# A change to a kernel

A Trainium2 kernel in raw Bass. Each change is traced through the code before it is run; then its result is given, and at the end why.

## The inputs

From the reference program:

~~~python
D_MODEL = 1024
BATCH = 1
SEQ = 1024
DEPTH = 1
DEC_BATCH = 8
DEC_SEQ = 1
PAST_LEN = 8192
PAGE_SIZE = 128
MIX_WIDTH = D_MODEL
LRU_WIDTH = (3 * MIX_WIDTH) // 8
LRU_HEADS = 6
LRU_HEAD_DIM = LRU_WIDTH // LRU_HEADS
CONV_WIDTH = 4
LRU_C = 8.0
MLSTM_WIDTH = (3 * MIX_WIDTH) // 8
MLSTM_HEADS = 4
MLSTM_HEAD_DIM = MLSTM_WIDTH // MLSTM_HEADS
MLSTM_CHUNK = 128
POOL_WIDTH = MIX_WIDTH - LRU_WIDTH - MLSTM_WIDTH
POOL_WINDOWS = (2, 4, 8, 16)
POOL_GROUPS = 4
POOL_GROUP_DIM = POOL_WIDTH // POOL_GROUPS
POOL_BUF = 15
D_FF = 4 * D_MODEL
EPS = 1e-6
IN_COLS = 2 * LRU_WIDTH + 4 * MLSTM_WIDTH + 2 * MLSTM_HEADS + POOL_WIDTH
kernel_name = "hybrid_rglru_mlstm_pool_decode_step"
~~~

The reference program's inputs, by name, type and shape:

~~~text
x_prompt: float32 [1, 1024, 1024]
x_sample: float32 [8, 1, 1024]
state_lru_h: float32 [1, 8, 384]
state_lru_conv: float32 [1, 8, 3, 384]
state_mlstm_C: float32 [1, 8, 4, 96, 96]
state_mlstm_n: float32 [1, 8, 4, 96]
state_mlstm_m: float32 [1, 8, 4]
state_pool: float32 [1, 8, 15, 256]
c_prompt: float32 [1, 1024]
c_sample: float32 [8, 1024]
norm1_g: float32 [1, 1024]
norm2_g: float32 [1, 1024]
w_ada: float32 [1, 1024, 6144]
b_ada: float32 [1, 6144]
w_in: float32 [1, 1024, 2568]
conv_w: float32 [1, 4, 384]
conv_b: float32 [1, 384]
lru_wa: float32 [1, 6, 64, 64]
lru_ba: float32 [1, 6, 64]
lru_wx: float32 [1, 6, 64, 64]
lru_bx: float32 [1, 6, 64]
lru_lam: float32 [1, 384]
mlstm_bi: float32 [1, 4]
mlstm_bf: float32 [1, 4]
mlstm_norm_g: float32 [1, 4, 96]
pool_w: float32 [1, 4, 64, 64]
pool_scale: float32 [1, 4, 64]
w_out: float32 [1, 1024, 1024]
w_ff1: float32 [1, 1024, 4096]
w_ff2: float32 [1, 4096, 1024]
final_g: float32 [1024]
~~~

## The kernel

This version passes the check below. Parts that the changes do not touch are left out, as marked.

~~~python
from contextlib import ExitStack
import numpy as np
import concourse.bass as bass
from concourse import mybir
ALU = mybir.AluOpType
ACT = mybir.ActivationFunctionType
AX_X = mybir.AxisListType.X
F32 = mybir.dt.float32
F32R = mybir.dt.float32r
P = 128
D = 1024
SEQ = 1024
DEC = 8
TOK = SEQ + DEC
CH = TOK // 3
NCH = 3
LAST = CH - DEC
KT = D // P
LRU_T = 3
ML_T = 3
POOL_T = 2
HEADS, HD = 4, 96
HV = HD + 1
CONV = 4
WINS = (2, 4, 8, 16)
HALVES = ((0, 64), (64, 128))
PBUF = 15
EPS = 1e-6
LC = 128
NLC = SEQ // LC
ROWS = HEADS * (NLC + 1)
VCOLS = HEADS * HD + 2 * HEADS
FF_BLOCKS = 4
FF_T = 4
FF_PARTS = KT // FF_T * FF_BLOCKS
HALF = FF_T * P
NADA = 6 * KT
AH = KT // 2
NPAIR = NADA // 2
ADA_START = (0, 4, 1, 5, 2, 6, 3, 7)
ADA_EARLY = [("ADA", i, h) for i in ADA_START for h in range(2)]
N_MIX = 2 * LRU_T + 3 * ML_T + POOL_T
N_KQO = LRU_T + 3 * ML_T
N_OUT = KT
OUT_USES = 2 * KT
RAW = 4
FUS = 4
NEG_BIG = -3.0e38
SUM_AT = (0, LC, CH - LC)
POOL_FIN = 2
# ... lines 51 to 59 stand in the diff
for _n, _w in (("g1", KT), ("g2", KT), ("gf", KT), ("b_ada", NADA), ("conv_w", LRU_T * CONV), ("conv_b", LRU_T),
               ("ba", LRU_T), ("bx", LRU_T), ("lam", LRU_T), ("pool_scale", POOL_T), ("inv_win", POOL_T),
               ("ml_g", ML_T), ("fix", POOL_T * PBUF), ("h0", LRU_T * DEC)):
    _COLS[_n] = (_at, _at + _w)
    _at += _w
NCOLS = _at
UNIT_KIND = [("k", 0), ("k", 1)] + [("xr", t) for t in range(3)] + [("k", 2)] + [("q", t) for t in range(3)] + \
            [("o", t) for t in range(3)] + [("u", t) for t in range(2)] + [("gr", t) for t in range(3)]
KQO = ("k", "q", "o")
IN_FIRST = {"xr": 0, "k": 3, "q": 6, "o": 9, "u": 12, "gr": 14}
# ... lines 70 to 101 stand in the diff
D:1:2 ADM:9 ADA:10:0 G1 ADA:10:1
D:2:0 ADT:10 R:16
D:2:1 ADM:10 R:18 G2
D:2:2 R:20 W:4 G3 ADA:11:0 R:19 R:21
D:3:0 ADA:11:1 G4
D:3:1 R:23 ADT:11 LRUC:0
D:3:2 ADM:11 W:5 ADA:12:0
D:4:0 R:22 ADA:12:1 LRUG:0 R:24 LRUA:0
D:4:1 LRUM:0
D:4:2 R:26 W:6
D:5:0 ADT:12 ADM:12 ADA:13:0 ADA:13:1 R:25 LRUC:1
D:5:1
D:5:2 ADT:13 R:27 ADM:13 ADA:14:0 LRUG:1 ADA:14:1
D:6:0 R:29 W:7 ADT:14 LRUA:1 R:28 R:30 ADM:14
D:6:1 LRUM:1
D:6:2 R:32 ADA:15:0
D:7:0
D:7:1 W:8 ADA:15:1 LRUC:2 R:31
D:7:2 ADT:15 LRUG:2 LRUA:2
D:8:0 R:33 ADM:15 ADA:16:0 W:9
D:8:1 R:35
D:8:2 R:34 ADA:16:1 R:36 W:10 LD:0 SMA TS TSD ADT:16 LRUM:2
D:9:0
D:9:1 R:38 R:37 LD:1 ADM:16 EX:0 ADA:17:0 S:0 SX:0 ADA:17:1 W:11 AB:0 R:39
D:9:2 ADT:17 U:0 NU:0 HN:0 CN:0 ADM:17 HM:0 EX:1 ADA:18:0 SMK S:1 SX:1 SMB:0
D:10:0 LD:2
D:10:1 LD:3 AB:1 NU:1 ADA:18:1 U:1 CN:1 HN:1
D:10:2 HM:1 R:41 R:40 LD:4 EX:2 W:12
D:11:0 SMB:1 S:2 SX:2 AB:2 NU:2 ADT:18 U:2 CN:2 ADM:18 HN:2 R:42
D:11:1 SMB:2 HM:2 R:44 EX:3 ADA:19:0 S:3 SX:3
D:11:2 SMB:3 AB:3 ADA:19:1 W:13 LDO:0 R:43 NU:3
D:12:0 ADT:19 U:3 HN:3 HM:3 R:45 CN:3 ADM:19 LD:5 ADA:20:0 EX:4 R:47
D:12:1 S:4 SX:4 ADA:20:1 Y:0 R:46 SMC AB:4 NU:4
D:12:2 R:48 U:4 ADT:20 HN:4 W:14 YD:0 R:50 HM:4 LD:6
D:13:0 Y:1 ADM:20 CN:4 ADA:21:0 EX:5 YD:1 R:49
D:13:1 S:5 ADA:21:1 POOLV:0 YS POOLS:0 POOLD:0 SX:5 W:15 YSD AB:5 NU:5 HN:5 HM:5
D:13:2 ADT:21 R:51 U:5 CN:5
D:14:0 Y:2 ADM:21 EX:6 YD:2
D:14:1 ADA:22:0 S:6 SX:6 R:53 AB:6 ADA:22:1 Y:3 POOLV:1
D:14:2 POOL:0:0 POOLS:1 NU:6 YD:3 R:52 POOLY:0:0 POOL:0:1 ADT:22 POOLY:0:1 HN:6 LD:7 POOL:0:2 POOLD:1 POOLY:0:2 ADM:22
    HM:6
D:15:0 U:6 Y:4 POOL:1:0 R:54 CN:6 POOLY:1:0 ADA:23:0 EX:7 POOL:1:1 W:16 R:56 YD:4
D:15:1 POOLY:1:1 S:7 SX:7 POOL:1:2 POOLY:1:2 ADA:23:1 R:55
D:15:2 Y:5 YD:5 AB:7 NU:7 ADT:23 HN:7
D:16:0 R:57 HM:7 Y:6 U:7 YD:6 CN:7 ADM:23
D:16:1 Y:7 W:17 YD:7
D:16:2
"""
def plan_mix():
    raws = [k for k in ADA_EARLY if k not in SPARE_PIECES]
    pairs = [i for i in range(NPAIR) if i not in ADA_START]
    early, pairs = pairs[:2], pairs[2:]
    early = [("ADA", i, h) for i in early for h in range(2)]
    raws += early
    for u in range(3, N_MIX):
        raws += [("W", u)] + [("ADA", pairs[u - 3], h) for h in range(2)]
    assert len(pairs) == N_MIX - 3
    out = []
    for word in MIX_ORDER.split():
        name, *args = word.split(":")
        out.append((name, *(int(a) for a in args)))
    return out, raws, ADA_EARLY + early
AUX = ["X0", "X1", "X2", "X3", "X4"]
def dense_use(u, c):
    return ((2 * c + u) % NCH, (2 * c + u) // NCH) if u < 2 else (c, u)
def bank_uses(plan):
    count = {b: 0 for b in AUX}
    use = {}
    def add(key, bank):
        use[key] = (bank, count[bank])
# ... lines 172 to 179 stand in the diff
            add(("ADA", s[1]), "X3" if s[1] in ADA_START[::2] else "X4")
        elif k == "ADT":
            add(s, "X1" if s[1] in ADA_START else "X4" if s[1] == NPAIR - 1 else "X3")
        elif k in ("G1", "G2", "G3", "G4", "Y", "YS"):
            add(s, "X3")
        elif k == "TS":
            for w in range(2):
                add(("TS", w), ("X3", "X4")[w])
        elif k == "LRUG":
            for g in range(2):
                for c in range(NCH):
                    add((*s, g, c), ("X0", "X1", "X2")[c])
        elif k == "S":
            add(("S", s[1]), "X0")
            add(("KT", s[1]), "X3")
        elif k == "AB":
            add(("A", s[1]), "X1")
            add(("B", s[1]), "X2")
        elif k == "U":
            add(s, "X0")
        elif k == "POOL":
            add(s, ("X1", "X2")[s[2] % 2])
    for n in (2, 3):
        for c in range(NCH):
            add(("NORM", n, c), ("X0", "X1", "X2")[c])
    add(("FIRST",), "X3")
    for c in range(NCH):
        add(("SUM", c), "X4")
    add(("NORM", 3, NCH), "X4")
    return use
class Rise:
    def __init__(self, sem):
        self.sem, self.base, self.off = sem, 0, 0
    @property
    def at(self):
        return self.base + self.off
    def enter(self, i, per):
        self.before, self.per = self.at, per
        self.base, self.off = self.before + i * per, 0
# ... lines 219 to 223 left out
def plan_pieces(plan):
    out = []
    for s in plan:
        if s[0] == "N":
# ... lines 228 to 237 left out
def build(nc, I, O):
# ... lines 239 to 241 left out
    full_at = {k: n for n, (k, _) in enumerate(pieces)}
    target = dict(pieces)
    P_MIX = len(pieces)
    P_CHUNK = [max(n for n, (_, w) in enumerate(pieces) if w[0] in ("Y", "Y3") and w[2] < (c + 1) * CH) + 1 for c in range(NCH)]
# ... lines 246 to 248 left out
    raw_seq += [("W", u) for u in range(N_MIX, N_MIX + RAW)]
# ... lines 250 to 256 left out
    OUT_LAST = {v: k for k, (v, _, _) in enumerate(OUT_STEPS)}
# ... lines 258 to 261 left out
    with ExitStack() as ctx:
# ... lines 263 to 327 left out
        SQ, SS = at("SQ", [P, 2, CH], rN), at("SS", [P, TOK], rN + 2 * CH * 4)
# ... lines 329 to 340 left out
        COLS, IDN, ONE = new("COLS", [P, NCOLS]), new("IDN", [P, P]), new("ONE", [P, P])
# ... lines 342 to 362 left out
        CS, TC = at("CS", [P, VH, HD], slot[11]), at("TC", [P, VH // 4, HD], slot[11] + VH * HD * 4)
        small = [slot[14] + 3 * HEADS * HD * 4 + i * HD * 4 for i in range(8)]
        K128, Q128 = at("K128", [P, HD], small[0]), at("Q128", [P, HD], small[1])
        V24, H24, S128 = at("V24", [P, VH], small[7]), at("H24", [P, VH], small[7] + 96), at("S128", [P, 4], small[7] + 192)
        K32, Q32, N32, H32, T32 = (at(n, [DEC * HEADS, HD], small[2 + i]) for i, n in enumerate(("K32", "Q32", "N32", "H32", "T32")))
        S32, D32 = at("S32", [DEC * HEADS, 4], small[7] + 224), at("D32", [DEC * HEADS, 8], small[7] + 256)
        assert top[0] <= nc.sbuf_usable_end, (top[0], nc.sbuf_usable_end)
        DB = [ctx.enter_context(nc.psum_tensor(f"D{c}", [P, 512], F32)) for c in range(NCH)]
        XB = {n: ctx.enter_context(nc.psum_tensor(n, [P, 512], F32)) for n in AUX}
        def dram(name, shape):
            return nc.dram_tensor(name, shape, F32).ap()
        k_d, q_d, o_d = (dram(n, [ML_T * P, SEQ]) for n in ("k_d", "q_d", "o_d"))
        v_d = dram("v_d", [NLC, P, HEADS * HV])
        sv_d, sk_d, sq_d, sh_d, sy_d = (dram(n, [DEC, HEADS * HD]) for n in ("sv_d", "sk_d", "sq_d", "sh_d", "sy_d"))
        nm_d, dec_d, sr_d = dram("nm_d", [ROWS, LC]), dram("dec_d", [ROWS, 1]), dram("sr_d", [DEC, HEADS, 4])
        def col(name, k=0, n=1, p0=0, p1=P):
            a = _COLS[name][0] + k
            return COLS[p0:p1, a:a + n]
        def heads(ap):
            return ap.rearrange("p (h d) -> p h d", h=HEADS)
        def colh(k, c):
            return COL[:, k, :].rearrange("p (h c) -> p h c", c=NLC + 1)[:, :, c]
        def wide(ap, n):
            return ap.unsqueeze(2).to_broadcast([ap.shape[0], ap.shape[1], n])
        def over(ap, n):
            return ap.unsqueeze(1).to_broadcast([ap.shape[0], n, ap.shape[1]])
        def tile(t, i, a, b):
            if isinstance(i, int):
                return t[:, i, a:b]
            return t[:, bass.ds(i, 1), a:b].rearrange("p a n -> p (a n)")
        def sem(name):
            return ctx.enter_context(nc.semaphore(name))
        d_full = [sem(f"dense{c}_full") for c in range(NCH)]
        d_free = [sem(f"dense{c}_free") for c in range(NCH)]
        x_full = {b: sem(f"{b}_full") for b in AUX}
        x_free = {b: sem(f"{b}_free") for b in AUX}
        raw_in = [sem(f"raw{r}_in") for r in range(RAW)]
        spare_in = [sem(f"spare{r}_in") for r in range(SPARE)]
        w_hi_ready, w_lo_ready = sem("w_hi_ready"), sem("w_lo_ready")
# ... lines 402 to 408 stand in the diff
        act_step, dve_step = sem("act_step"), sem("dve_step")
        ld_x = [sem(f"ld_x{c}") for c in range(NCH)]
        pool_step = sem("pool_step")
        u_kept, u_small = sem("u_kept"), sem("u_small")
        ada_half = sem("ada_half")
        win_lower = [sem(f"windows{j}_lower") for j in range(POOL_T)]
        win_upper, win_joined = sem("windows0_upper"), [sem(f"windows{j}_joined") for j in range(POOL_T)]
        ld_idn, sel_ready = sem("ld_idn"), sem("sel_ready")
        ld_cols, ld_small, ld_c, ld_wv = sem("ld_cols"), sem("ld_small"), sem("ld_c"), sem("ld_wv")
        ld_w = [sem(f"ld_w{u}") for u in range(N_EARLY_W)]
        ld_xres = [sem(f"ld_xres{m}") for m in range(KT)]
        ones_ready, sig_c, c_ready = sem("ones_ready"), sem("sig_c"), sem("c_ready")
        wv_hi, wv_lo = sem("wv_hi"), sem("wv_lo")
        v_ready, v8_ready, v8_stored = sem("v_ready"), sem("v8_ready"), sem("v8_stored")
        v_stored = [sem(f"v_stored{b}") for b in range(2)]
        st_stored = [sem(f"st_stored{b}") for b in range(2)]
        ga, gv = sem("gate_rows_act"), sem("gate_rows_dve")
        nm_ready, nm_stored, int_ready, dec_stored, ld_dec = (sem(n) for n in (
            "nm_ready", "nm_stored", "int_ready", "dec_stored", "ld_dec"))
        la, lv = sem("lam_act"), sem("lam_dve")
        xc_ready, ah_ready, m2_ready, mult_ready, h_ready = (sem(n) for n in (
            "xc_ready", "ah_ready", "m2_ready", "mult_ready", "h_ready"))
        ts_stored, u_diff = sem("ts_stored"), [sem(f"u{j}_diff") for j in range(POOL_T)]
        ld_kqv = [sem(f"ld_kqv{b}") for b in range(2)]
        ld_nm, ld_o, ld_mask = sem("ld_nm"), sem("ld_o"), sem("ld_mask")
        ex_ready, ex_exp, cn_ready = sem("ex_ready"), sem("ex_exp"), sem("cn_ready")
        z_ready, z_root, hm_ready = sem("z_ready"), sem("z_root"), sem("hm_ready")
        sma_t, sma_e, sr_stored = sem("sma_t"), sem("sma_e"), sem("sr_stored")
        ld_st, ld_s, ld_bdl = sem("ld_state"), sem("ld_s"), sem("ld_bdl")
        smb_h, h_stored, ld_h32 = sem("smb_h"), sem("h_stored"), sem("ld_h32")
        smc_z, smc_root, smc_y, y_stored, ld_y8 = (sem(n) for n in ("smc_z", "smc_root", "smc_y", "y_stored", "ld_y8"))
        inv_done = sem("inv_done")
        diag_ready, inv_kept, scaled = sem("diag_ready"), sem("inv_kept"), sem("scaled")
        fin_pool = sem("fin_pool")
        ring_hi, ring_lo, sums_ready = sem("ring_hi"), sem("ring_lo"), sem("sums_ready")
        seven_full = {b: sem(f"{b}_seven_full") for b in AUX}
        seven_free = {b: sem(f"{b}_seven_free") for b in AUX}
        sums_kept = sem("sums_kept")
        f_hi, f_lo, f_sums = sem("f_hi"), sem("f_lo"), sem("f_sums")
# ... lines 448 to 451 left out
        LAST_KQ = max(u for u, (kind, _) in enumerate(UNIT_KIND) if kind in ("k", "q"))
        def st_count(u, b):
            return sum((NCH if v == LAST_KQ else 1) for v, (kind, _) in enumerate(UNIT_KIND[:u]) if v % 2 == b and kind in KQO)
# ... lines 455 to 462 left out
        def raw_slot(u):
            return raw_at[("W", u)] % RAW
# ... lines 465 to 471 left out
        def load_raw(e, n):
# ... lines 473 to 475 left out
            else:
                u = key[1]
                e.dma_start(RAWW[:, n % RAW, :], I["W"][in_unit(u)]).then_inc(raw_in[n % RAW], 16)
        def used(e, key):
            if key[0] == "W":
# ... lines 481 to 487 left out
        def mod_ready(e):
            b, n = use[("ADT", NPAIR - 1)]
            e.wait_ge(x_free[b], n + 1)
        def bank(key):
            return XB[use[key][0]]
        def wait_full(e, key):
            b, n = use[key]
            e.wait_ge(x_full[b], n + 1)
# ... lines 496 to 507 left out
        SEVEN_A, SEVEN_B, SEVEN_C = ("X0", "X2"), ("X3", "X4"), "X1"
# ... lines 509 to 606 left out
        SECOND_A, SECOND_B = (DB[2], DB[0], XB["X0"], XB["X3"]), (XB["X1"], DB[1], XB["X2"], XB["X4"])
# ... lines 608 to 641 left out
        def _(sp):
# ... lines 643 to 651 left out
            for n, key in enumerate(sp_raws):
# ... lines 653 to 661 left out
                for what in SP_AFTER.get(n, ()):
                    if what == "wv":
                        sp.dma_start(WV_raw[:], I["wv"]).then_inc(ld_wv, 16)
                    elif what[0] == "x":
                        load_x(int(what[1]))
                    else:
                        u = int(what[1])
                        sp.dma_start(WR[u][:], I["W"][in_unit(u)]).then_inc(ld_w[u], 16)
# ... lines 670 to 783 left out
            for u in range(N_MIX + RAW, U_FF):
                r = (u + R0) % RAW
                sp.wait_ge(w_lo_ready, u - RAW + 1)
                sp.dma_start(RAWW[:, r, :], I["W"][N_MIX + (u - N_MIX) % KT]).then_inc(raw_in[r], 16)
# ... lines 788 to 800 left out
            def load_mlp(b, i):
# ... lines 802 to 804 left out
                if i < FF_T:
                    sp.dma_start(RAWW[:, r, :], I["W"][at_w + k + i]).then_inc(raw_in[r], 16)
                elif 0 < b < FF_PARTS - 1:
                    m, h = {4: (1, 0), 5: (1, 1), 6: (0, 0), 7: (0, 1)}[i]
                    m += at_w + KT
                    sp.dma_start(RAWW[:, r, :].rearrange("p (e n) -> p e n", e=PAIRS),
                                 I["W"][m:at_w + 2 * KT:2, :, (k + 2 * h) * P:(k + 2 * h + 2) * P].rearrange("e p n -> p e n")
                                 ).then_inc(raw_in[r], 16)
                else:
                    m = at_w + KT + 2 * (i - FF_T)
                    sp.dma_start(RAWW[:, r, :].rearrange("p (e n) -> p e n", e=2),
                                 I["W"][m:m + 2, :, k * P:(k + FF_T) * P].rearrange("e p n -> p e n")).then_inc(raw_in[r], 16)
# ... lines 817 to 894 left out
        def _(pool):
# ... lines 896 to 908 left out
            def add_square(n, c, s, square=None):
                pool.wait_ge(sq_ready, (n if square is None else square) + (N_SQ + 1))
                nc.gpsimd.tensor_tensor(SS[:, c * CH:(c + 1) * CH], SS[:, c * CH:(c + 1) * CH], SQ[:, s, :],
                                        ALU.add).then_inc(ss_done, 1)
                pool.wait_ge(ss_done, n + 1)
            nc.gpsimd.memset(SS[:], 0.0).then_inc(ss_zero, 1)
            for s in plan:
                k = s[0]
                if k == "W":
# ... lines 918 to 923 left out
                elif k == "N":
# ... lines 925 to 947 left out
            def clear():
                nc.gpsimd.memset(SS[:], 0.0).then_inc(ss_zero, 1)
# ... lines 950 to 970 left out
            pool.wait_ge(ss_zero, 2)
# ... lines 972 to 1001 left out
            pool.wait_ge(ss_zero, 3)
            for o, (f, h, c) in enumerate(second_steps(True)):
                if o < QUAD or (o - QUAD) % 4 < 3:
                    add_square(N_SQ + added_before(o) - 1, c, o % 2, N_SQ + o)
            pool.wait_ge(scaled, POOL_FIN)
            pool.wait_ge(inv_kept, 1)
            for kt in range(POOL_FIN):
                nc.gpsimd.tensor_tensor(OUTN[:, kt, (NCH - 1) * CH:], XG[kt][:], INVS[:], ALU.mult).then_inc(fin_pool, 1)
        @block.scalar
        def _(act):
            step = Rise(act_step)
            def link(ins):
                step.off += 1
                ins.then_inc(act_step, 1)
                act.wait_ge(act_step, step.at)
            def w_hi(u, raw, s, landed, bank=NCH - 1, uses=None, to=None):
                if raw is None:
                    act.wait_ge(ld_w[u], 16)
                else:
                    act.wait_ge(raw_in[raw], landed)
                if to is not None and uses is None:
                    pass
                elif uses is None and u >= 2:
                    bank, n = dense_use(u - 2, NCH - 1)
                    act.wait_ge(d_full[bank], n + 1)
                elif uses is not None:
                    act.wait_ge(d_full[bank], uses)
                nc.scalar.activation(W_hi[:, s, :] if to is None else to[:], WR[u][:] if raw is None else RAWW[:, raw, :],
                                     ACT.Copy).then_inc(w_hi_ready, 1)
            def hi(n, hi_v, fu_v):
                act.wait_ge(full_ready, n + 1)
                nc.scalar.activation(hi_v, fu_v, ACT.Copy).then_inc(hi_ready, 1)
            def hi_key(key):
                h, _, f = views(key)
                hi(full_at[key], h, f)
            def hi_norm(n, hi_v, lo_v, fu_v, shift, kt):
                if kt in SHIFTED[shift > 0]:
                    hi(n, hi_v, fu_v)
                else:
                    act.wait_ge(full_ready, n + 1)
                    nc.scalar.activation(hi_v, fu_v, ACT.Identity, bias=MOD[:, shift + kt, 0:1])
                    nc.scalar.activation(fu_v, fu_v, ACT.Identity, bias=MOD[:, shift + kt, 0:1]).then_inc(hi_ready, 1)
            def root(norm, c):
# ... lines 1045 to 1050 stand in the diff
            link(nc.scalar.activation(LS[:, 0, :], col("lam", 0, LRU_T), ACT.Abs))
            nc.scalar.activation(LS[:, 0, :], LS[:, 0, :], ACT.Exp, scale=-1.0).then_inc(la, 1)
            act.wait_ge(lv, 1)
            nc.scalar.activation(LS[:, 2, :], LS[:, 1, :], ACT.Ln).then_inc(la, 1)
            act.wait_ge(ones_ready, 7)
            for s in plan:
                k = s[0]
                if k == "SQ":
                    _, c, part = s
                    act.wait_ge(ld_x[c], 16)
# ... lines 1061 to 1067 stand in the diff
                    k0 = 2 * s[1]
                    nc.scalar.activation(WV_hi[:, k0:k0 + 2, :], WV_raw[:, k0:k0 + 2, :], ACT.Copy).then_inc(wv_hi, 1)
                elif k == "W":
                    if s[1] < N_EARLY_W:
                        w_hi(s[1], None, s[1] % 2, None)
                    else:
                        seq = raw_at[s]
                        w_hi(s[1], seq % RAW, s[1] % 2, 16 * (seq // RAW + 1))
                elif k == "R":
                    raw_used(act, s[1] - RAW)
                    load_raw(act, s[1])
                elif k == "ADA" and s[2]:
                    i, key = ADA_ORDER.index(s[1]), ("ADA", s[1])
                    if i:
                        wait_full(act, ("ADT", ADA_ORDER[i - 1]))
                    wait_full(act, key)
                    nc.scalar.activation(ADS[:], bank(key)[:, 0:2 * P], ACT.Copy).then_inc(free(key), 1)
                elif k == "NS":
                    root(s, s[1])
                elif k == "N":
                    hi_norm(full_at[s], *views(s), 0, s[2])
                elif k == "D":
                    _, u, c = s
                    a, b = c * CH, (c + 1) * CH
                    d, n = dense_use(u, c)
                    act.wait_ge(d_full[d], n + 1)
                    kind, t = UNIT_KIND[u]
                    src = DB[d][:, 0:CH]
                    samples = DB[d][:, LAST:CH]
                    if kind == "xr":
                        n = CH if c < NCH - 1 else LAST
                        if c == NCH - 1:
                            link(nc.scalar.activation(XS[:, t, :, CONV - 1], samples, ACT.Copy))
                        nc.scalar.activation(XR[t][:, CONV - 1 + a:CONV - 1 + a + n], src[:, 0:n], ACT.Copy).then_inc(d_free[d], 1)
                    elif kind in KQO:
                        n = ML_T * KQO.index(kind) + t
                        fn, scale = (ACT.Sigmoid, 1.0) if kind == "o" else (ACT.Copy, HD ** -0.5 if kind == "k" else 1.0)
                        if st_count(u, u % 2) and c == 0:
                            act.wait_ge(st_stored[u % 2], 16 * st_count(u, u % 2))
# ... lines 1107 to 1113 left out
                    else:
                        q = NCH * t + c
                        back = [("D", N_MIX - LRU_T + (q - 2) // NCH, (q - 2) % NCH)] if q >= 2 else [("N", NCH - 1, KT)]
# ... lines 1117 to 1171 left out
                elif k == "POOLY":
                    key = ("POOL", *s[1:])
                    n = full_at[key]
                    hi_v, _, fu_v = views(key)
# ... lines 1176 to 1202 left out
            for k, (v, c, m) in enumerate(OUT_STEPS):
# ... lines 1204 to 1208 left out
                nc.scalar.activation(SQ[:, k % 2, :], X[:, m, c * CH:(c + 1) * CH], ACT.Square).then_inc(sq_ready, 1)
# ... lines 1210 to 1385 left out
            for q in range(FF_T * NCH):
                if q >= 2:
# ... lines 1388 to 1394 left out
                    nc.scalar.activation(GT[:, q % 2, :], (XB["X3"] if q == 5 else DB[q % NCH])[:, 0:CH], ACT.Relu
# ... lines 1396 to 1411 left out
            for o, (f, h, c) in enumerate(second_steps(True)):
# ... lines 1413 to 1425 left out
                nc.scalar.activation(SQ[:, o % 2, :], X[:, 2 * f + h, c * CH:(c + 1) * CH], ACT.Square).then_inc(sq_ready, 1)
# ... lines 1427 to 1430 left out
        def _(dve):
# ... lines 1432 to 1446 left out
            for ins in (V.memset(CTX[:, CW:], 0.0), V.memset(ONE[:], 1.0), V.memset(EPT[:], EPS), V.memset(GTE[:], 0.0), V.memset(MP[:], 0.0),
# ... lines 1448 to 1456 left out
                j, (bk, n) = 2 * key[1], use[key]
                wait_full(dve, key)
                ps = XB[bk][:, 0:32].rearrange("p (e b) -> p e b", e=2)[:, :, 0:DEC + 1]
                put_free(V.tensor_tensor(MOD[:, j:j + 2, :], ps, wide(col("b_ada", j, 2), DEC + 1), ALU.add), key)
                if j // KT in (1, 4):
                    link(V.scalar_tensor_tensor(out=MOD[:, j:j + 2, :], in0=MOD[:, j:j + 2, :], scalar=1.0,
                                                in1=wide(col("g1" if j < 2 * KT else "g2", j % KT, 2), DEC + 1), op0=ALU.add, op1=ALU.mult))
            def normed(x, norm, kt, n, shift, scale, rows=None):
                c, inv = norm[-1], bank(norm)
                if kt < KT:
                    _, _, a, w = norm_target(c, kt)
                    v = FU[:, slot_free(n), 0:w] if rows is None else rows
                    one = V.scalar_tensor_tensor(out=v, in0=x[:, kt, a:a + w], scalar=MOD[:, scale + kt, 0:1],
                                                 in1=inv[:, 0:w], op0=ALU.mult, op1=ALU.mult)
                    if kt in SHIFTED[shift > 0]:
                        link(one)
                        one = V.tensor_scalar(v, v, MOD[:, shift + kt, 0:1], None, ALU.add)
                    one.then_inc(full_ready, 1)
                else:
                    v = FU[:, slot_free(n), 0:KT * DEC].rearrange("p (k b) -> p k b", k=KT) if rows is None else rows
                    link(V.tensor_tensor(v, x[:, :, SEQ:], over(inv[:, LAST:CH], KT), ALU.mult))
                    link(V.tensor_tensor(v, v, MOD[:, scale:scale + KT, 1:], ALU.mult))
                    V.tensor_tensor(v, v, MOD[:, shift:shift + KT, 1:], ALU.add).then_inc(full_ready, 1)
            def inverse_root(norm, c):
                dve.wait_ge(root_ready, NORMS.index(norm) + 1)
                link(V.reciprocal(bank(norm)[:, 0:CH], SS[:, c * CH:(c + 1) * CH]))
            dve.wait_ge(la, 1)
            tell(V.tensor_scalar(LS[:, 1, :], LS[:, 0, :], 1.0, None, ALU.add), lv, 1)
            link(V.tensor_scalar(LS[:, 3, :], LS[:, 1, :], -1.0, None, ALU.add))
            link(V.tensor_tensor(LS[:, 3, :], LS[:, 0, :], LS[:, 3, :], ALU.subtract))
            link(V.reciprocal(LS[:, 4, :], LS[:, 1, :]))
            link(V.tensor_tensor(LS[:, 3, :], LS[:, 3, :], LS[:, 4, :], ALU.mult))
            dve.wait_ge(la, 2)
            link(V.tensor_tensor(LS[:, 3, :], LS[:, 3, :], LS[:, 2, :], ALU.add))
            link(V.tensor_scalar(LS[:, 0, :], col("lam", 0, LRU_T), 0.0, None, ALU.min))
            link(V.tensor_tensor(LS[:, 0, :], LS[:, 0, :], LS[:, 3, :], ALU.subtract))
            tell(V.tensor_scalar(LS[:, 4, :], LS[:, 0, :], 8.0, None, ALU.mult), lv, 2)
            tell(V.tensor_scalar(LS[:, 5, :], LS[:, 0, :], -8.0, None, ALU.mult), lv, 3)
            for s in plan:
# ... lines 1496 to 1506 stand in the diff
                    normed(X0T, ("NS", s[1]), s[2], full_at[s], 0, KT)
                    if s[2] == KT - 1:
                        dve.wait_ge(full_ready, full_at[s] + 1)
                        dve.sem_inc(free(("NS", s[1])), 1)
                elif k == "ADM":
                    modulation(("ADT", s[1]))
                elif k == "W" and s[1] < N_DVE_W:
                    u = s[1]
                    dve.wait_ge(w_hi_ready, u + 1)
                    V.tensor_tensor(W_lo[:, u, :], WR[u][:], W_hi[:, u, :].bitcast(F32), ALU.subtract).then_inc(w_lo_ready, 1)
                elif k == "WV":
                    k0 = 2 * s[1]
                    dve.wait_ge(wv_hi, s[1] + 1)
                    V.tensor_tensor(WV_lo[:, k0:k0 + 2, :], WV_raw[:, k0:k0 + 2, :], WV_hi[:, k0:k0 + 2, :].bitcast(F32), ALU.subtract).then_inc(wv_lo, 1)
                elif k == "V":
                    t = s[1]
                    wait_full(dve, s)
                    ps = bank(s)
                    if t < NLC:
                        if t >= 2:
                            dve.wait_ge(v_stored[t % 2], 16 * (t // 2))
                        tell(V.tensor_copy(VS[t % 2][:, :, 0:HD], heads(ps[:, 0:HEADS * HD])), v_ready, t + 1)
                        put_free(V.tensor_copy(GTE[:, :, t], ps[:, HEADS * HD:VCOLS]), s)
                    else:
                        tell(V.tensor_copy(VS8[:], ps[0:DEC, 0:HEADS * HD]), v8_ready, 1)
                        put_free(V.tensor_copy(GTE[0:DEC, :, t], ps[0:DEC, HEADS * HD:VCOLS]), s)
                elif k == "G1":
                    dve.wait_ge(ld_small, 16 * 5)
                    wait_full(dve, s)
                    ps = bank(s)
                    link(V.tensor_scalar(GR[:, R_I, :], ps[0:ROWS, 0:LC], GB[:, 0:1], None, ALU.add))
                    put_free(V.tensor_scalar(GR[:, R_F, :], ps[0:ROWS, LC:2 * LC], GB[:, 1:2], None, ALU.add), s)
                    dve.wait_ge(ga, 1)
                    tell(V.tensor_scalar(GR[:, R_U, :], GR[:, R_T, :], 1.0, None, ALU.add), gv, 1)
                    link(V.tensor_scalar(GR[:, R_C, :], GR[:, R_U, :], -1.0, None, ALU.add))
                    link(V.tensor_tensor(GR[:, R_C, :], GR[:, R_T, :], GR[:, R_C, :], ALU.subtract))
                    link(V.reciprocal(GR[:, R_LF, :], GR[:, R_U, :]))
                    link(V.tensor_tensor(GR[:, R_C, :], GR[:, R_C, :], GR[:, R_LF, :], ALU.mult))
                    dve.wait_ge(ga, 2)
# ... lines 1546 to 1548 left out
                    link(V.tensor_tensor_scan(GR[:, R_BC, :], ONE[0:ROWS, :], GR[:, R_LF, :], 0.0, ALU.mult, ALU.add))
# ... lines 1550 to 1604 left out
                elif k == "D" and UNIT_KIND[s[1]][0] == "gr":
                    _, u, c = s
# ... lines 1607 to 1631 left out
                    put_free(V.tensor_tensor(KW[:], heads(bank(("KT", c))[:, 0:HEADS * HD]), wide(colh(1, c), HD), ALU.mult), ("KT", c))
                    dve.wait_ge(ex_exp, c + 1)
                    wait_full(dve, ("S", c))
                    put_free(V.tensor_tensor(EX[:], bank(("S", c))[:, 0:HEADS * LC].rearrange("p (h t) -> p h t", h=HEADS), EX[:], ALU.mult), ("S", c))
# ... lines 1636 to 1905 left out
            def add(b, name, p):
                ps = (SECOND_A if name in ("M1", "U2", "U3", "C21") else SECOND_B)[p]
                m = 2 * p + (name in ("U3", "R2", "C21", "M5"))
                c = 2 if name in ("R1", "R2") else 0 if name in ("M1", "M2", "C21") else 1
                w = LAST if c == 2 else CH
                dve.wait_ge(second_done, read_at(b, name, p))
                added_so_far(b, name, p)
                if c == 2:
                    step.off += 1
                    V.tensor_tensor(T84[:, p, :], ps[:, LAST:CH], MOD[:, 5 * KT + m, 1:DEC + 1], ALU.mult).then_inc(dve_step, 1)
                V.scalar_tensor_tensor(out=X[:, m, c * CH:c * CH + w], in0=ps[:, 0:w], scalar=MOD[:, 5 * KT + m, 0:1],
                                       in1=X[:, m, c * CH:c * CH + w], op0=ALU.mult, op1=ALU.add).then_inc(added, 1)
# ... lines 1918 to 2041 left out
        def _(pe):
            T = nc.tensor
            def take(key):
                b, n = use[key]
                if n:
                    pe.wait_ge(x_free[b], n)
                return XB[b]
            def done(ins, key):
                ins.then_inc(x_full[use[key][0]], 1)
            def ada(i, half):
                raw = raw_wait(pe, ("ADA", i, half))
                ps = take(("ADA", i)) if half == 0 else bank(("ADA", i))
                for j in range(AH):
                    k = (AH * half + j) * (DEC + 1)
                    one = T.matmul(ps[32 * j:32 * j + 32, 0:2 * P], CTX[:, k:k + 32],
                                   raw.rearrange("p (e k n) -> p e k n", e=2, k=AH)[:, :, j, :],
                                   start=(half == 0), stop=(half == 1), tile_position=(0, 32 * j))
                if half:
                    done(one, ("ADA", i))
                else:
                    one.then_inc(ada_half, 1)
            def ada_turn(key):
                bk, n = use[("ADA", key[1])]
                pe.wait_ge(x_free[bk], n + 1)
                ps = take(key)
                for e in range(2):
                    one = T.matmul(ps[:, 16 * e:16 * e + DEC + 1], ADS[:, e * P:(e + 1) * P], SEL[:], start=True, stop=True)
                done(one, key)
            def sum_squares(key, c, added, upto):
                pe.wait_ge(added, upto)
                ps = take(key)
                done(T.matmul(ps[:, 0:CH], ONE[:], SS[:, c * CH:(c + 1) * CH], start=True, stop=True), key)
            def dense(s, c, hi, lo, bank, k0=0, k1=KT, into=None):
                w_his, w_los = s if isinstance(s, tuple) else (W_hi[:, s, :], W_lo[:, s, :])
                out = (DB[bank] if into is None else into)[:, 0:CH]
                for kt in range(k0, k1):
                    w_h, w_l = w_his[:, kt * P:(kt + 1) * P], w_los[:, kt * P:(kt + 1) * P]
                    a, b = c * CH, (c + 1) * CH
                    T.matmul(out, w_h, hi[:, kt, a:b], start=(kt == 0), stop=False)
                    T.matmul(out, w_h, lo[:, kt, a:b], start=False, stop=False)
                    one = T.matmul(out, w_l, hi[:, kt, a:b], start=False, stop=(kt == KT - 1))
                if k1 == KT:
                    one.then_inc(d_full[bank], 1)
            pe.wait_ge(c_ready, 1)
            pe.wait_ge(sel_ready, 1)
# ... lines 2087 to 2094 stand in the diff
                    ada_turn(s)
                elif k == "V":
                    t = s[1]
                    a = t * LC
                    m = min(LC, TOK - a)
                    pe.wait_ge(wv_lo, 4)
                    pe.wait_ge(lo_ready, norm_done((a + m - 1) // CH))
                    ps = take(s)
                    for kt in range(KT):
                        h, l = H_hi[:, kt, a:a + m], H_lo[:, kt, a:a + m]
                        T.matmul(ps[0:m, 0:VCOLS], h, WV_hi[:, kt, :], start=(kt == 0), stop=False)
                        T.matmul(ps[0:m, 0:VCOLS], h, WV_lo[:, kt, :], start=False, stop=False)
                        one = T.matmul(ps[0:m, 0:VCOLS], l, WV_hi[:, kt, :], start=False, stop=(kt == KT - 1))
                    done(one, s)
                elif k == "D":
                    _, u, c = s
                    if u >= 2:
                        pe.wait_ge(w_lo_ready, u + 1)
                        pe.wait_ge(lo_ready, norm_done(c))
                        pe.wait_ge(d_free[c], u)
                        dense(u % 2, c, H_hi, H_lo, c)
                elif k == "DK":
                    _, u, c, k0, k1 = s
                    d, n = dense_use(u, c)
                    pe.wait_ge(w_lo_ready, u + 1)
                    if n and k0 == 0:
                        pe.wait_ge(d_free[d], n)
                    for kt in range(k0, k1):
                        pe.wait_ge(lo_ready, full_at[("N", c, kt)] + 1)
                        dense(u % 2, c, H_hi, H_lo, d, kt, kt + 1)
                elif k == "G1":
                    b, n = use[("V", NLC)]
                    pe.wait_ge(x_free[b], n + 1)
                    ps = take(s)
                    T.transpose(ps[0:ROWS, 0:LC], GTE[:, 0:HEADS, :].rearrange("p g c -> p (g c)"), IDN[:])
                    done(T.transpose(ps[0:ROWS, LC:2 * LC], GTE[:, HEADS:, :].rearrange("p g c -> p (g c)"), IDN[:]), s)
                elif k == "G2":
                    pe.wait_ge(gv, 2)
                    ps = take(s)
                    T.matmul(ps[0:1, 0:ROWS], GR[:, R_BC, LC - 1:LC], IDN[0:ROWS, 0:ROWS], start=True, stop=True)
                    done(T.matmul(ps[0:1, ROWS:2 * ROWS], GR[:, R_M, LC - 1:LC], IDN[0:ROWS, 0:ROWS], start=True, stop=True), s)
                elif k == "G3":
                    pe.wait_ge(gv, 3)
                    done(T.matmul(take(s)[0:ROWS, 0:1], MP[:], ONE[0:1, 0:1], start=True, stop=True), s)
                elif k == "G4":
                    pe.wait_ge(ga, 4)
                    pe.wait_ge(int_ready, 1)
                    ps = take(s)
                    for i, r in enumerate((R_A, R_W, R_INT, R_EM)):
                        one = T.transpose(ps[:, i * ROWS:(i + 1) * ROWS], GR[:, r, :], IDN[0:ROWS, 0:ROWS])
                    done(one, s)
                elif k == "LRUG":
# ... lines 2147 to 2149 left out
                    for g in range(2):
                        for c in range(NCH):
                            key = (*s, g, c)
                            done(T.matmul(take(key)[:, 0:CH], BDL[:, g * LRU_T + t, :], XC[:, c * CH:(c + 1) * CH], start=True, stop=True), key)
                elif k == "TS":
# ... lines 2155 to 2157 left out
                    for w in range(2):
                        ps = take(("TS", w))
                        for j in range(ML_T):
                            one = T.transpose(ps[0:DEC, j * P:(j + 1) * P], SG[:, w * ML_T + j, :], IDN[:])
                        done(one, ("TS", w))
                elif k == "S":
# ... lines 2164 to 2166 left out
                    ps = take(("KT", c))
                    for h in range(HEADS):
                        one = T.transpose(ps[:, h * HD:(h + 1) * HD], K96[b][:, h, :], IDN[0:HD, 0:HD])
                    done(one, ("KT", c))
                    ps = take(s)
                    for h in range(HEADS):
                        one = T.matmul(ps[:, h * LC:(h + 1) * LC], K96[b][:, h, :], Q96[b][:, h, :], start=True, stop=True)
                    done(one, s)
                elif k == "AB":
# ... lines 2176 to 2182 left out
                    ps = take(("B", c))
                    for h in range(HEADS):
                        one = T.matmul(ps[:, h * HV:(h + 1) * HV], Q96[b][:, h, :], CN[:, h, :], start=True, stop=True)
                    done(one, ("B", c))
                    bk, n = use[("S", c)]
                    pe.wait_ge(x_free[bk], n + 1)
                    ps = take(("A", c))
                    for h in range(HEADS):
                        one = T.matmul(ps[:, h * HV:(h + 1) * HV], EX[:, h, :], VB[b][:, h, :], start=True, stop=True)
                    done(one, ("A", c))
                elif k == "U":
# ... lines 2194 to 2196 left out
                    ps = take(s)
                    for h in range(HEADS):
                        one = T.matmul(ps[0:HD, h * HV:(h + 1) * HV], KW[:, h, :], VB[c % 2][:, h, :], start=True, stop=True)
                    done(one, s)
                elif k == "Y":
                    c = s[1]
                    pe.wait_ge(hm_ready, c + 1)
                    ps = take(s)
# ... lines 2205 to 2207 left out
                    done(one, s)
                elif k == "YS":
                    pe.wait_ge(ld_y8, 16)
                    ps = take(s)
                    for j in range(ML_T):
                        one = T.transpose(ps[:, j * DEC:(j + 1) * DEC], HS8[:, j * P:(j + 1) * P], IDN[0:DEC, 0:DEC])
                    done(one, s)
                elif k == "POOL":
                    _, j, c = s
# ... lines 2217 to 2219 left out
                    done(T.matmul(take(s)[:, 0:CH], BDP[:, j, :], ST[u % 2][:, c * CH:(c + 1) * CH], start=True, stop=True), s)
            def first_pair():
                for c in range(NCH):
                    into = [None, None]
                    for j in range(2):
# ... lines 2225 to 2227 left out
                        if k == 2 * NCH - 1:
                            into[j] = take(("FIRST",))
# ... lines 2230 to 2234 left out
                        if k == 0:
                            sum_squares(("NORM", 2, 2), 2, ss_done, NCH * KT)
# ... lines 2237 to 2386 left out
            for k, (v, c, m) in enumerate(OUT_STEPS):
# ... lines 2388 to 2393 left out
                if k == KT + 1:
                    sum_squares(("NORM", 2, 0), 0, ss_done, KT)
            sum_squares(("NORM", 2, 1), 1, ss_done, NCH * KT - 1)
# ... lines 2397 to 2406 left out
            def column_sums(c):
                pe.wait_ge(ss_done, N_SQ + added_before(QUAD + 4 * c + 2))
                ps = take(("SUM", c))
                for i, off in enumerate(SUM_AT):
                    T.matmul(ps[:, i:i + 1], SS[:, c * CH + off:c * CH + off + LC], ONE[:, 0:1], start=(i == 0), stop=False)
                pe.wait_ge(sq_ready, 2 * N_SQ + QUAD + 4 * c + 4)
                for i, off in enumerate(SUM_AT):
                    one = T.matmul(ps[:, i:i + 1], SQ[:, 1, off:off + LC], ONE[:, 0:1], start=False, stop=(i == 2))
                done(one, ("SUM", c))
            def spread(c, key):
                pe.wait_ge(diag_ready, c + 1)
                ps = take(key)
                T.matmul(ps[:, 0:2 * LC], ONE[:], DG[c][:, 0:2, :].rearrange("p a n -> p (a n)"), start=True, stop=True)
                done(T.matmul(ps[:, 2 * LC:CH], ONE[:], DG[c][:, 2, 3 * LC - CH:], start=True, stop=True), key)
# ... lines 2421 to 2429 left out
def kernel(**inputs):
# ... lines 2431 to 2447 left out
    W = np.concatenate([units(xr), units(k), units(q), units(o), units(u), units(gr), units(a["w_out"][0])] + mlp)
    wv = np.concatenate([v, ig, fg], axis=1).reshape(KT, P, VCOLS).transpose(1, 0, 2)
# ... lines 2450 to 2476 left out
    arrays = {
        "x": np.concatenate([a["x_prompt"][0], a["x_sample"][:, 0]]).T,
        "c": np.concatenate([a["c_prompt"], a["c_sample"]]).reshape(DEC + 1, KT, P).transpose(2, 1, 0),
        "W": W, "WADA": units(a["w_ada"][0]), "wv": wv, "cols": cols, "ident": np.eye(P, dtype=f32),
# ... lines 2481 to 2490 left out
    I = {n[3:]: nc.dram_tensor(n, v.shape, mybir.dt.from_np(v.dtype), kind="ExternalInput").ap() for n, v in arrays.items()}
# ... lines 2492 to 2507 left out
~~~

## The check

Each version is built for the chip and then run in the instruction-level simulator with its race detector on. The run must end, and the outputs must be finite and agree with the reference within bounds. A version can fail by a data race, a semaphore race, a deadlock, NaN or inf, wrong values, a read of memory that it has not written, or a refusal by the build. The simulator fills memory that was never written with NaN and refuses most reads of bytes that still belong to an earlier tile. The race detector takes semaphore waits and drains, with what follows from them, as order. Queue order serves between TensorE's matmuls and transposes, except in the row-tile case below; on another engine it does not order a compute instruction's write after an earlier compute instruction's read, whatever the distance. It also counts as data races, when nothing orders them, two engines on one PSUM bank and 32-partition quadrant, reads included; two matmuls from different row tiles of one tiling mode into one bank and quadrant; and two Pool instructions in which different Q7 cores both read or both write the same 16 partitions, the cores being counted from each operand's start partition. A wait on an engine's compute instruction covers its earlier compute instructions. Most reads of SBUF or PSUM bytes last written under another tensor's name are refused, padding included.

## Change 1, to the kernel above

~~~diff
--- before.py
+++ after.py
@@ -51,9 +51,10 @@
 POOL_STORED = (4, 6)
 SPARE = 4
 SPARE_PIECES = [k for n, k in enumerate(ADA_EARLY) if n % (RAW + SPARE) >= RAW]
-SP_AFTER = {5: ("w0",), 7: ("w1",), 15: ("wv", "x1"), 17: ("x2",), 18: ("w2",)}
+SP_AFTER = {3: ("w0", "x1"), 5: ("w1",), 15: ("wv", "x2"), 17: ("w2",)}
 N_EARLY_W = 3
 N_DVE_W = 2
+N_PE_SQ = 2
 R0 = NADA - N_EARLY_W - len(SPARE_PIECES)
 _COLS = {}
 _at = 0
@@ -70,32 +71,20 @@
 def unit_of(kind, t):
     return UNIT_KIND.index((kind, t))
 MIX_ORDER = """
-ADA:0:0 ADA:0:1 SQ:0:0 SQ:0:1 ADA:4:0 ADT:0 ADM:0 ADA:4:1 NS:0 ADA:1:0 ADT:4 ADM:4 ADA:1:1 N:0:0 N:0:1 ADA:5:0 ADT:1 ADM:1 W:0 ADA:5:1
-DK:0:0:0:2 ADA:2:0 ADT:5 ADM:5 W:1 N:0:2 N:0:3 ADA:2:1 DK:1:0:0:2 ADA:6:0 ADT:2 ADM:2 ADA:6:1 DK:0:0:2:4
-    ADA:3:0 ADT:6 ADM:6 N:0:4 N:0:5 DK:1:0:2:4 ADA:3:1 ADA:7:0 ADT:3 ADM:3 DK:0:0:4:6 ADA:7:1 ADT:7 ADM:7 N:0:6 N:0:7 DK:1:0:4:6
+SQ:0:0 ADA:0:0 SQ:0:1 NS:0 ADA:0:1 ADA:4:0 ADT:0 ADM:0 ADA:4:1 ADT:4 ADM:4 W:0 N:0:0 N:0:1
+SQ:1:0 SQ:1:1 ADA:1:0 DK:0:0:0:2 ADA:1:1 NS:1 ADA:5:0 ADT:1 ADM:1 W:1 ADA:5:1 DK:1:0:0:2 ADT:5 ADM:5 N:1:0 N:0:2 N:0:3 N:1:1
+ADA:2:0 ADA:2:1 DK:0:1:0:1 DK:0:0:2:3 ADA:6:0 ADT:2 ADM:2 DK:1:0:2:3 ADA:6:1 DK:0:0:3:4 DK:1:0:3:4 ADT:6 ADM:6 N:0:4 N:1:2 N:0:5 N:1:3
+DK:0:1:1:2 ADA:3:0 ADA:3:1 DK:0:1:2:3 ADA:7:0 DK:0:0:4:5 ADT:3 ADM:3 DK:1:0:4:5 ADA:7:1 DK:0:1:3:4 ADT:7 ADM:7 N:0:6 N:1:4 N:0:7 N:1:5 N:1:6 N:1:7
+DK:0:0:5:6 DK:1:0:5:6
 WV:0 DK:0:0:6:7
-WV:1 DK:1:0:6:7
-WV:2 DK:0:0:7:8
-WV:3 DK:1:0:7:8
-D:0:0 SQ:1:0
-D:1:0 SQ:1:1 V:0 NS:1 ADA:8:0 N:1:0 N:1:1 V:1 N:1:2 N:1:3 DK:0:1:0:1
-DK:1:1:0:1
-N:1:4 DK:0:1:1:2
-DK:1:1:1:2
-N:1:5 DK:0:1:2:3
-DK:1:1:2:3
-N:1:6 DK:0:1:3:4
-DK:1:1:3:4
-N:1:7 DK:0:1:4:5
-DK:1:1:4:5
-R:12 ADA:8:1 DK:0:1:5:6
-SQ:2:0 DK:1:1:5:6
-DK:0:1:6:7
-DK:1:1:6:7
-SQ:2:1 DK:0:1:7:8
-DK:1:1:7:8
-D:0:1 ADT:8
-D:1:1 V:2 NS:2 N:2:8 N:2:0 R:13 N:2:1 N:2:2 V:3 N:2:3 N:2:4 N:2:5 N:2:6 V:4 N:2:7 ADM:8 DK:0:2:0:8
+WV:1 DK:0:1:4:5 DK:1:0:6:7
+WV:2 DK:0:0:7:8 DK:1:0:7:8
+WV:3 D:0:0 DK:0:1:5:6
+D:1:0 DK:0:1:6:7
+DK:0:1:7:8
+D:0:1 DK:1:1:0:8
+D:1:1 V:0 ADA:8:0 SQ:2:0 V:1 SQ:2:1 NS:2
+R:12 ADA:8:1 V:2 N:2:8 N:2:0 R:13 N:2:1 N:2:2 V:3 N:2:3 N:2:4 N:2:5 ADT:8 N:2:6 V:4 N:2:7 ADM:8 DK:0:2:0:8
 W:2 V:5
 D:0:2 R:14 DK:1:2:0:8
 ADA:9:0 ADA:9:1 R:15 V:6 V:7 W:3 V:8 R:17 ADT:9
@@ -172,8 +161,10 @@
         count[bank] += 1
     for s in plan:
         k = s[0]
-        if k == "NS":
-            add(s, ("X0", "X3", "X0")[s[1]])
+        if k == "SQ" and s[1] < N_PE_SQ and s[2] == 0:
+            add(("NS", s[1]), ("X0", "X2")[s[1]])
+        elif k == "NS" and s[1] >= N_PE_SQ:
+            add(s, "X0")
         elif k == "V":
             add(s, ("X1", "X2")[s[1] % 2])
         elif k == "ADA" and s[2] == 0:
@@ -402,7 +393,7 @@
         full_ready = sem("full_ready")
         hi_ready, lo_ready = sem("hi_ready"), sem("lo_ready")
         sq_ready, ss_done = sem("sq_ready"), sem("ss_done")
-        ss1_done = sem("ss1_done")
+        ss1_done, sq_summed = sem("ss1_done"), sem("sq_summed")
         root_ready = sem("root_ready")
         NORMS = [("NS", c) for c in range(NCH)] + [("NORM", 2, c) for c in range(NCH)]
         ss_zero = sem("ss_zero")
@@ -1045,6 +1036,14 @@
                 wait_full(act, norm)
                 nc.scalar.activation(SS[:, c * CH:(c + 1) * CH], bank(norm)[:, 0:CH], ACT.Sqrt, bias=EPT[:], scale=1.0 / D
                                      ).then_inc(root_ready, 1)
+            def square_taken(n):
+                c, kt = n // KT, n % KT
+                if c >= N_PE_SQ:
+                    act.wait_ge(ss1_done, n - N_PE_SQ * KT + 1)
+                elif kt == KT - 1:
+                    wait_full(act, ("NS", c))
+                else:
+                    act.wait_ge(sq_summed, c * (KT - 1) + kt + 1)
             act.wait_ge(ld_c, 16)
             nc.scalar.activation(CTS[:], CTX[:, 0:CW], ACT.Sigmoid).then_inc(sig_c, 1)
             act.wait_ge(ld_cols, 16)
@@ -1061,7 +1060,7 @@
                     for kt in range(part * KT // 2, (part + 1) * KT // 2):
                         n = c * KT + kt
                         if n >= 2:
-                            act.wait_ge(ss1_done, n - 1)
+                            square_taken(n - 2)
                         nc.scalar.activation(SQ[:, n % 2, :], X0T[:, kt, c * CH:(c + 1) * CH], ACT.Square).then_inc(sq_ready, 1)
                 elif k == "WV":
                     act.wait_ge(ld_wv, 16)
@@ -1496,11 +1495,13 @@
                 k = s[0]
                 if k == "SQ":
                     _, c, part = s
+                    if c < N_PE_SQ:
+                        continue
                     dve.wait_ge(ss_zero, 1)
                     for n in range(c * KT + part * KT // 2, c * KT + (part + 1) * KT // 2):
                         dve.wait_ge(sq_ready, n + 1)
                         tell(V.tensor_tensor(SS[:, c * CH:(c + 1) * CH], SS[:, c * CH:(c + 1) * CH], SQ[:, n % 2, :], ALU.add),
-                             ss1_done, n + 1)
+                             ss1_done, n - N_PE_SQ * KT + 1)
                 elif k == "NS":
                     inverse_root(s, s[1])
                 elif k == "N":
@@ -2087,8 +2088,21 @@
             pe.wait_ge(ones_ready, 7)
             for s in plan:
                 k = s[0]
-                if k == "NS":
-                    sum_squares(s, s[1], ss1_done, (s[1] + 1) * KT)
+                if k == "SQ" and s[1] < N_PE_SQ:
+                    _, c, part = s
+                    key = ("NS", c)
+                    if part == 0:
+                        take(key)
+                    for kt in range(part * KT // 2, (part + 1) * KT // 2):
+                        n = c * KT + kt
+                        pe.wait_ge(sq_ready, n + 1)
+                        one = T.matmul(bank(key)[:, 0:CH], ONE[:], SQ[:, n % 2, :], start=(kt == 0), stop=(kt == KT - 1))
+                        if kt < KT - 1:
+                            one.then_inc(sq_summed, 1)
+                        else:
+                            done(one, key)
+                elif k == "NS" and s[1] >= N_PE_SQ:
+                    sum_squares(s, s[1], ss1_done, (s[1] + 1 - N_PE_SQ) * KT)
                 elif k == "ADA":
                     ada(s[1], s[2])
                 elif k == "ADT":
~~~

### Trace

Step 1. The hunks in diff order.
- `SP_AFTER` moves the SP loads of w0, w1, w2, x1 and x2. `N_PE_SQ = 2` is new.
- `MIX_ORDER` interleaves chunks 0 and 1 of SQ, NS, N and DK, and delays V:0.
- `bank_uses`: NS 0 is claimed at SQ:0:0 on X0, NS 1 at SQ:1:0 on X2, and NS 2 stays on X0.
- `sq_summed` is a new semaphore.
- ACT: `square_taken` replaces the `ss1_done` wait before a SQ slot is rewritten.
- DVE: SQ is skipped for c < 2, with its `ss_zero` wait. `ss1_done` is rebased by 16.
- PE: it sums squares straight from SQ into the NS bank. `sum_squares` stays for chunk 2 only.

Step 2. Are the new matmul operands legal and complete? `T.matmul(bank(key)[:, 0:CH], ONE[:], SQ[:, n % 2, :], start=(kt == 0), stop=(kt == KT - 1))` has K = 128 and 344 columns, which is 1376 bytes and fits one 2 KiB bank. ONE is written by the DVE memset behind `ones_ready`. SQ already serves as a matmul operand in `column_sums`. ADA:0:0 falls between kt 3 and kt 4 of chunk 0, but it writes X3, so its first matmul clears no bits of X0. The group in X0 stays intact.

Step 3. SQ slot reuse, by numbers. At n=2 ACT waits `square_taken(0)`, so `sq_summed` >= 1, given by PE kt=0. At n=8, n-2=6 needs `sq_summed` >= 7, and chunk 0 gives exactly seven. At n=9, n-2=7 waits for NS 0 full. At n=10, c=1 and kt=0, it needs 8, the first increment of chunk 1. At n=16 it needs 14, the last. At n=17 it waits for NS 1 full on X2. At n=18 it needs `ss1_done` >= 1, which DVE gives for n=16 as 16-16+1. At n=23 it needs 6. PE then waits for (2+1-2)*8 = 8, and DVE ends at 23-16+1 = 8. The counts agree, and no reader loses its slot.

Step 4. Bank turns. X0 has NS 0 as use 0 and NS 2 as use 1, so NS 2 waits `x_free` >= 1, raised after N:0:7. X2 has NS 1 as use 0 and V:1 as use 1, whose take waits for the free after N:1:7. DVE reaches N:1:7 before V:1 in the plan. X1 serves eight ADT turns before V:0. These turns close through `take`.

Step 5. Do the split DK pieces cover the contraction? DK:0:0 runs 0:2, 2:3, 3:4, 4:5, 5:6, 6:7, 7:8. DK:1:0 has the same cuts. DK:0:1 has eight single pieces. DK:1:1 is 0:8. Banks are 0, 1, 2 and then bank 0 use 1. That last waits `d_free[0]` >= 1, and D:0:0 stands before DK:1:1:0:8. Each piece waits on `lo_ready` for its own N. No cycle shows there.

Step 6. Is MOD ready for each N? N:0:0 and N:0:1 need ADM:0 and ADM:4, both earlier. N:c:2 and 3 need ADM:1 and ADM:5; 4 and 5 need ADM:2 and ADM:6; 6 and 7 need ADM:3 and ADM:7. All are placed earlier, chunk 1 included.

Step 7. Could the loads hang? SP puts x1 after piece 3, x2 and wv after piece 15, and w2 after piece 17. Piece 15 should need only a use as early as ADA:5:1, which of the x and w loads depends on x0, x1 and w0 at most. The lines that choose the slots are left out, and nothing printed makes a cycle.

Step 8. Which orderings left with the removed DVE work? The old DVE SQ branch held `dve.wait_ge(ss_zero, 1)` before adding into SS. Through `ss1_done`, PE and `x_full`, that also ordered ACT's later write of SS after Pool's memset. Now c = 0 and c = 1 take `continue` before that wait. Who else orders `nc.gpsimd.memset(SS[:], 0.0).then_inc(ss_zero, 1)` before `nc.scalar.activation(SS[:, c * CH:(c + 1) * CH], bank(norm)[:, 0:CH], ACT.Sqrt, ...)`?

Step 9. ACT's waits up to NS:0 are `ld_c`, `ld_cols`, its own `act_step`, `lv`, `ones_ready` 7, `ld_x[0]`, `sq_summed` and `x_full` of X0. None names `ss_zero`. PE's waits are `c_ready`, `sel_ready`, `ones_ready`, `sq_ready` and ADA's raw load. The incrementers of `sel_ready` and some of `ones_ready` are left out. Even if Pool raised one in its omitted prologue, that would precede the memset and could not cover it.

Step 10. Can a later Pool instruction cover it? The plan loop follows the memset at once. Its printed branches are W and N, and before NS:0 the plan has only SQ:0:0, ADA:0:0 and SQ:0:1. N:0:0 and W:0 come afterwards. Part of Pool's loop is left out, but PE's prologue waits sit ahead of the plan and ACT's listed waits name no plan result of Pool. So the memset of SS[:, 0:344] and ACT's write of the same bytes have no path between them.

Step 11. Does the same hold after the write? DVE's `V.reciprocal(bank(norm)[:, 0:CH], SS[:, c * CH:(c + 1) * CH])` waits only on `root_ready`, so this read also is unordered with the memset. In real time the memset probably ends long before eight squares are summed, so values would come out right. The check asks for order through waits, however, and engines are unsynchronized, as the Trainium skill's architecture page ("The Big Picture") says.

Step 12. For chunk 1 the root writes SS[:, 344:688] after NS 1 is full. N pieces on Pool may have ordered the memset by then through `lo_ready`, but chunk 0 has no such help. Chunk 2 still waits `ss_zero` on DVE.

Step 13. Weighing. Slot counts, bank turns, DK coverage and MOD order hold. One fault stands: Pool's zeroing of SS against ACT's square-root write of chunk 0, left without order when the `ss_zero` wait went to chunk 2 only. It does not depend on the schedule. The remaining doubt is an unseen `ss_zero` wait in DVE's omitted setup lines. The forecast is a data race on SS.

Verdict before the run: it fails with a data race (chance of passing: 12 in 100).

### Result

The version failed with a data race.

~~~text
RaceCondition: Single-core race (core 0)
WRITE(SS_128) without proper synchronization with prior op WRITE(SS_128) which is Pool instruction #5, but this WRITE is only synchronized with Pool instructions through #4.
Prior Instruction I-652 :  PL Memset out=[dt.float32@SS_128_set:[[1032, 128], [1, 1032]]] mode=Const constant=0  update:S[ss_zero]++1
Current Instruction I-1197 : ACT Activation wait:S[X0_full]>=1 out=[dt.float32@SS_128_set:[[1032, 128], [1, 344]]] in=[dt.float32@X0_set:[[512, 128], [1, 344]], dt.float32@EPT_148_set:[[1, 128], [1, 1]], 0.0009765625, 0] func=ActivationFunctionType.Sqrt  update:S[root_ready]++1
~~~

## Trying a fix

Steps 8 to 10 found this fault. Pool #5, I-652, zeroes all 1032 columns of `SS`. ACT's I-1197 root writes columns 0 to 343 after only `X0_full` >= 1, covering Pool through #4. A wait on `ss_zero` before the root restores the missing order, also for chunk 1.

~~~diff
--- before.py
+++ after.py
@@ -1083,4 +1083,5 @@
                     nc.scalar.activation(ADS[:], bank(key)[:, 0:2 * P], ACT.Copy).then_inc(free(key), 1)
                 elif k == "NS":
+                    act.wait_ge(ss_zero, 1)
                     root(s, s[1])
                 elif k == "N":
~~~

The wait puts each NS root after the memset, and DVE's reciprocal follows through `root_ready`. Pool issues the memset before its plan loop, so no plan result holds it back. Later increments of `ss_zero` come from Pool after the counted one. The direct squares in `SQ` keep their counts. What remains is a second fault hidden by the first, likely in an order that rests on left-out lines, such as piece loads or slot reuse. Chance of passing: 77 in 100.

The patched version passed the check.

The pass confirms that the added wait, with what follows from it, closes the reported race, and the check found no second fault behind it; the patched version was not run on a chip. It cures the fault. ACT's root needs the memset finished, so no order that the program does not need is added and no part of the change is given up. Chunk 2 already inherits the order through DVE's own wait, so there the new one is redundant. Chunk 1's is redundant too, since ACT has already passed the same wait at NS:0. No run tested chunk 1 alone, and the printed code shows no other place to mend.

## Why change 1 failed

The rule is the check's statement that semaphore waits, with what follows from them, make order. Before the change, DVE's `dve.wait_ge(ss_zero, 1)` ordered its adds, and PE and ACT inherited that through `ss1_done` and the bank's full count. The architecture page calls unsynchronized access to the same memory a real hazard. A memset still running on the chip could overwrite roots with zeros. ACT must first wait for x and eight squares, so a collision seems improbable; not run.

The trace in hindsight. The trace's forecast was right. Steps 8 to 10 decided it, and they hold. Step 12's possible help for chunk 1 is plausible, though not through the full count of X2, which PE raises at SQ:1:1. PE waits on `lo_ready` at DK:0:0:0:2, then finishes ADA:1:1, and ACT waits for that full count at ADA:1:1 before NS:1. If Pool raises the counted `lo_ready` in its left-out N lines, chunk 1's root was ordered after the memset even before the patch, and the try's phrase "also for chunk 1" names an order that was not missing. Recounted: `sq_summed` needs 1 at n=2, 7 at n=8, 8 at n=10 and 14 at n=16; `ss1_done` needs 1 at n=18 and 6 at n=23 and ends at 8.

Steps 9 and 10 rested partly on left-out Pool and prologue lines. The message settles that doubt, since it orders the root only behind Pool instructions that precede the memset. Step 7's claim about piece 15 was a guess; the patched version, which keeps those loads, shows no hang in the simulator. Step 11's timing remark was also a guess, not run. Step 13's doubt about an unseen DVE wait is settled by the failure.

To carry over. When a reduction moves from one engine to another and the old engine's branch is skipped, list every wait in that branch and check that each later reader or writer that needs it still inherits it, here the wait on the initial memset.
